# A change to a kernel

A Trainium2 kernel in raw Bass. Each change is traced through the code before it is run; then its result is given, and at the end why.

## The inputs

From the reference program:

~~~python
D_MODEL = 2048
BATCH = 1
SEQ = 256
DEPTH = 2
N_DIFF_HEADS = 8
DIFF_HEAD_DIM = 64
DIFF_V_DIM = 2 * DIFF_HEAD_DIM
ATTN_WIDTH = N_DIFF_HEADS * DIFF_V_DIM
CONV_WIDTH = D_MODEL - ATTN_WIDTH
CONV_K = 3
IN_PROJ_WIDTH = 3 * ATTN_WIDTH + 3 * CONV_WIDTH
D_FF = -(-8 * D_MODEL // (3 * 256)) * 256
ROPE_THETA = 10000.0
EPS = 1e-6
Q_BLOCK = 128
kernel_name = 'hybrid_diffattn_shortconv_encoder'
_drawn_inputs = setup_inputs
def setup_inputs(seed: int = 0) -> dict:
    key = jax.random.key(seed)
    ks = jax.random.split(key, 15)
    f32 = jnp.float32
    nrm = lambda k, shape, s: jax.random.normal(k, shape, f32) * s
    return {
        'x': nrm(ks[0], (BATCH, SEQ, D_MODEL), 1.0),
        'norm_mix': 1.0 + nrm(ks[1], (DEPTH, D_MODEL), 0.02),
        'w_in': nrm(ks[2], (DEPTH, D_MODEL, IN_PROJ_WIDTH), D_MODEL ** -0.5),
        'lambda_q1': nrm(ks[3], (DEPTH, DIFF_HEAD_DIM), 0.1),
        'lambda_k1': nrm(ks[4], (DEPTH, DIFF_HEAD_DIM), 0.1),
        'lambda_q2': nrm(ks[5], (DEPTH, DIFF_HEAD_DIM), 0.1),
        'lambda_k2': nrm(ks[6], (DEPTH, DIFF_HEAD_DIM), 0.1),
        'subln': 1.0 + nrm(ks[7], (DEPTH, DIFF_V_DIM), 0.02),
        'conv_w': nrm(ks[8], (DEPTH, CONV_K, CONV_WIDTH), CONV_K ** -0.5),
        'w_out': nrm(ks[9], (DEPTH, D_MODEL, D_MODEL), D_MODEL ** -0.5),
        'norm_ffn': 1.0 + nrm(ks[10], (DEPTH, D_MODEL), 0.02),
        'w_gate': nrm(ks[11], (DEPTH, D_MODEL, D_FF), D_MODEL ** -0.5),
        'w_up': nrm(ks[12], (DEPTH, D_MODEL, D_FF), D_MODEL ** -0.5),
        'w_down': nrm(ks[13], (DEPTH, D_FF, D_MODEL), D_FF ** -0.5),
        'norm_final': 1.0 + nrm(ks[14], (D_MODEL,), 0.02),
    }
def setup_inputs(seed=0):
    import zlib
    import numpy as np
    out = dict(_drawn_inputs(seed))
    spreads = {}
    factors = {'subln': 4.078, 'norm_ffn': 3.237, 'norm_final': 2.782}
    for name, (base, spread) in spreads.items():
        noise = np.random.default_rng([zlib.crc32(name.encode()), seed]).standard_normal(out[name].shape)
        drawn = base * np.exp(spread * noise) if base else spread * noise
        out[name] = __import__('jax').numpy.asarray(drawn.astype(out[name].dtype))
    for name, factor in factors.items():
        out[name] = (out[name] * factor).astype(out[name].dtype)
    return out
~~~

## The kernel

This version passes the check below. Parts that the changes do not touch are left out, as marked.

~~~python
import math
import numpy as np
from concourse import mybir
import concourse.bass as bass
F32 = mybir.dt.float32
F32R = mybir.dt.float32r
BF16 = mybir.dt.bfloat16
ALU = mybir.AluOpType
ACT = mybir.ActivationFunctionType
AX_X = mybir.AxisListType.X
P = 128
S = 256
QT = S // P
DM = 2048
DEPTH = 2
HEADS = 8
HD = 64
# ... lines 18 to 20 left out
EPS = 1e-6
THETA = 10000.0
KT = DM // P
FT = FF // P
CT = CW // P
COLS = 512
BT = COLS // P
NCH = DM // COLS
UNIT_KT = 2
LOAD_KT = 2 * UNIT_KT
NRAW = 4
NSPLIT = 4
# ... lines 33 to 38 stand in the diff
NGU = 2 * FF // COLS
NORMS = 2 * DEPTH + 1
# ... lines 41 to 46 left out
class Block:
    def __init__(self, plan, layer, name, i, by_tokens, units):
        self.layer, self.name, self.i = layer, name, i
        self.by_tokens, self.units = by_tokens, units
        self.tiles = QT if by_tokens else BT
        self.unit0, self.tile0, self.low0 = plan.units, plan.tiles, plan.lows
# ... lines 53 to 57 left out
    def slot(self, k):
        return (self.unit0 + k) % NSPLIT
    def raw(self, k):
        return (self.unit0 + k) // 2 % NRAW, (self.unit0 + k) % 2
    def landed(self, k):
# ... lines 63 to 65 left out
class Plan:
    def __init__(self):
        self.units = self.tiles = self.lows = self.taken = 0
        self.blocks = []
        self.by = {}
        for layer in range(DEPTH):
            for name, n, by_tokens, units in (("qk", NQK, False, UNITS), ("v", NV, True, UNITS),
                                              ("gate", 3 * NG, False, UNITS), ("out", NCH, True, UNITS),
                                              ("gu", NGU, True, UNITS), ("down", NCH, True, DUNITS)):
                for i in range(n):
                    b = Block(self, layer, name, i, by_tokens, units)
                    self.by[layer, name, i] = b
                    self.blocks.append(b)
    def owner(self, unit):
# ... lines 80 to 86 stand in the diff
    end = nc.sbuf_top
    place = [start]
    def at(name, shape, dtype, offset):
        return nc.alloc_sbuf_tensor_at(name, shape, dtype, offset=offset)
    def put(name, shape, dtype):
        offset = place[0]
        size = 2 if dtype == BF16 else 4
        place[0] = offset + -(-int(np.prod(shape[1:])) * size // 32) * 32
        assert place[0] <= end, (name, place[0], end)
        return at(name, shape, dtype, offset)
    raw = put("raw", [P, NRAW, LOAD_KT, COLS], F32)
    whi = put("whi", [P, NSPLIT, UNIT_KT, COLS], F32R)
    wlo = put("wlo", [P, NSPLIT, UNIT_KT, COLS], F32R)
    resid = put("resid", [P, QT, DM], F32)
    xg_at = place[0]
    xg = put("xg", [P, KT, 2 * S], F32R)
# ... lines 103 to 105 left out
    ev = put("ev", [P, BT, S], F32)
    rms_bc = put("rms_bc", [P, S], F32)
    unused_squares = put("unused_squares", [P, COLS], BF16)
# ... lines 109 to 116 stand in the diff
    neg_lam = put("neg_lam", [P, DEPTH], F32)
    sub_gain = put("sub_gain", [P, DEPTH], F32)
    neg_max = put("neg_max", [P, 2 * QT], F32)
    exp_sum = put("exp_sum", [P, 2 * QT], F32)
    exp_inv = put("exp_inv", [P, 2 * QT], F32)
    o_sq = put("o_sq", [P, QT], F32)
    o_ms = put("o_ms", [P, QT], F32)
    o_rms = put("o_rms", [P, QT], F32)
    spot = [shared]
    def share(name, shape, dtype):
        offset = spot[0]
        spot[0] = offset + int(np.prod(shape[1:])) * 4
# ... lines 129 to 139 stand in the diff
    q_hi = share("q_hi", [P, S], F32R)
    k_hi = share("k_hi", [P, S], F32R)
# ... lines 142 to 146 left out
    q_scaled = at("q_scaled", [P, S], F32, swapped_at + 8 * S)
    lam_at = swapped_at - 4 * KT * 2 * S
    lambdas = at("lambdas", [P, DEPTH, 2, 2, HD], F32, lam_at)
    lam_prod = at("lam_prod", [P, DEPTH * 2, HD], F32, lam_at + 4 * DEPTH * 4 * HD)
# ... lines 151 to 156 stand in the diff
    TURN = bank[6]
    MIX = bank[7]
    XT = [bank[4 + i] for i in range(BT)]
# ... lines 160 to 171 stand in the diff
    tile_done = sem("tile_done")
    unit_taken = sem("unit_taken")
    x_turned = sem("x_turned")
    rms_spread = sem("rms_spread")
    scores_done = sem("scores_done")
    turned = sem("turned")
# ... lines 178 to 183 stand in the diff
    lam_exped = sem("lam_exped")
    silu_done = sem("silu_done")
# ... lines 186 to 190 left out
    wt_copied = sem("wt_copied")
    o_squared = sem("o_squared")
# ... lines 193 to 198 stand in the diff
    lam_step = sem("lam_step")
    xg_ready = sem("xg_ready")
# ... lines 201 to 204 left out
    rope_step = sem("rope_step")
    rope_done = sem("rope_done")
# ... lines 207 to 220 left out
    o_ms_ready = sem("o_ms_ready")
    o_rms_ready = sem("o_rms_ready")
    gated = sem("gated")
    lo_bits = lambda ap: ap.bitcast(F32)
    def over_tiles(ap):
        return ap.unsqueeze(1).to_broadcast([P, BT, S])
    def cols_of(c):
        return slice(COLS * c, COLS * (c + 1))
# ... lines 229 to 232 left out
    w_in_v = w_in.rearrange("l (t p) n -> p l t n", p=P)
    w_out_v = w_out.rearrange("l (t p) n -> p l t n", p=P)
    w_gate_v = w_gate.rearrange("l (t p) n -> p l t n", p=P)
    w_up_v = w_up.rearrange("l (t p) n -> p l t n", p=P)
    w_down_v = w_down.rearrange("l (t p) n -> p l t n", p=P)
    with nc.Block() as block:
# ... lines 239 to 247 stand in the diff
                if number >= NRAW and half == 0:
                    sp.wait_ge(weights_ready, 2 * (number - NRAW) + 2)
                layer = blk.layer
                if blk.name == "gu":
                    src, t = (w_gate_v, w_up_v)[half], UNIT_KT * (k - half)
                    sp.dma_start(raw[:, slot, :, half * S:(half + 1) * S],
                                 src[:, layer, t:t + LOAD_KT, blk.i * S:(blk.i + 1) * S]
                                 ).then_inc(raw_landed[slot][half], 16)
                    return
                src, first = {"qk": (w_in_v, 0), "v": (w_in_v, NQK), "gate": (w_in_v, NQK + NV),
                              "out": (w_out_v, 0), "down": (w_down_v, 0)}[blk.name]
                t = UNIT_KT * k
# ... lines 260 to 270 stand in the diff
                sp.dma_start(out[0, P * q:P * (q + 1), 0:DM // 2], resid[:, q, 0:DM // 2]).then_inc(stored, 16)
            sp.wait_ge(stored, 16 * QT)
        @block.gpsimd
        def _(pool):
            def rms(norm):
                pool.wait_ge(ms_ready, norm + 1)
                pool.tensor_tensor(rms_tok[:], mean_sq[:], neg_half[:], ALU.pow).then_inc(rms_ready, 1)
# ... lines 278 to 289 stand in the diff
                scale = q_scale[:].to_broadcast([P, S])
                pool.tensor_tensor(q_scaled[:], q, scale, ALU.mult).then_inc(stage_step, 1)
                pool.tensor_tensor(q_hi[:], q, scale, ALU.mult).then_inc(stage_step, 1)
                pool.tensor_copy(k_hi[:], k).then_inc(stage_step, 1)
                pool.wait_ge(stage_step, 3 * n + 3)
                pool.tensor_tensor(q_lo[:], q_scaled[:], lo_bits(q_hi[:]), ALU.subtract)
# ... lines 296 to 310 stand in the diff
                else:
                    rms(0)
                for c in range(NQK):
                    swap(layer, c)
                pool.wait_ge(rope_done, layer * NQK + NQK)
# ... lines 316 to 335 left out
        def _(act):
            def split(blk, first, last):
                for k in range(first, last):
                    unit = blk.unit0 + k
                    slot, half = blk.raw(k)
                    if blk.name != "gu":
                        act.wait_ge(raw_landed[slot][half], blk.landed(k))
                    elif half == 0:
                        act.wait_ge(raw_landed[slot][0], blk.landed(k))
                        act.wait_ge(raw_landed[slot][1], blk.landed(k))
                    if unit >= NSPLIT:
                        prior, i = plan.owner(unit - NSPLIT)
                        if i == prior.units - 1:
                            act.wait_ge(tile_done, prior.tile0 + prior.tiles)
                        else:
                            act.wait_ge(unit_taken, prior.taken0 + i + 1)
                    act.activation(whi[:, blk.slot(k)], raw[:, slot, half * UNIT_KT:(half + 1) * UNIT_KT, :],
                                   ACT.Copy).then_inc(hi_ready, 1)
            def low_halves(blk, ev_free=None):
                if ev_free is not None:
                    act.wait_ge(ev_free[0], ev_free[1])
                for j in range(BT):
                    act.wait_ge(tile_done, blk.tile0 + j + 1)
                    act.activation(ev[:, j, :], bank[blk.bank(j)][:, S:2 * S], ACT.Copy).then_inc(low_copied, 1)
# ... lines 360 to 367 stand in the diff
                    if before > 0:
                        act.wait_ge(squared, before)
# ... lines 370 to 386 stand in the diff
                    tap = layer * (3 * CT) + (C_CONV + CT + BT * u + j)
                    act.wait_ge(z_ready, layer * CT + (BT * u + j + 1))
                    act.activation(ev[:, j, :], gates[:, CT + BT * u + j, :], ACT.Copy, scale=consts[:, tap:tap + 1]
                                   ).then_inc(conv_mid, 1)
            def conv_out(layer, u, first=0, last=BT):
                for j in range(first, last):
                    act.wait_ge(gated, layer * CT + (BT * u + j + 1))
                    act.activation(mixed[:, HEADS + BT * u + j, 0:S], ev[:, j, :], ACT.Copy).then_inc(conv_hi, 1)
# ... lines 395 to 405 left out
            def hidden_out(layer, g):
                for i in range(2):
                    t = 2 * g + i
                    act.wait_ge(hidden_turned, layer * FT + t + 1)
                    act.activation(hidden[:, t, 0:S], XT[t % BT][:, 0:S], ACT.Copy).then_inc(hidden_hi, 1)
            def exps(layer, h):
                act.wait_ge(max_ready, (layer * HEADS + h) * 2 + 2)
                for m in range(2):
                    for q in range(QT):
                        c = m * QT + q
                        last = act.activation(probs[:, m, q, :], SCORE[m][:, S * q:S * (q + 1)], ACT.Exp,
                                              bias=neg_max[:, c:c + 1], accum_out=exp_sum[:, c:c + 1])
                last.then_inc(probs_done, 1)
            def copy_weights(layer, h):
                act.wait_ge(turned, layer * HEADS + (h + 1))
                act.activation(wt[:].rearrange("p k q -> p (k q)"), TURN[:], ACT.Copy).then_inc(wt_copied, 1)
            def head_squares(layer, h):
                act.wait_ge(heads_mixed, layer * HEADS + (h + 1))
                for q in range(QT):
# ... lines 425 to 430 stand in the diff
                               ).then_inc(o_hi, 1)
# ... lines 432 to 450 stand in the diff
                    split(blk, 2, 4)
                    normed(mix, NCH - 1)
                    split(blk, 4, UNITS)
                if layer > 0:
                    act.wait_ge(tile_done, at_block[layer, "qk", 0].tile0)
                act.dma_start(cos_r[:], tables_d[0]).then_inc(tables_landed, 16)
                act.dma_start(sin_r[:], tables_d[1]).then_inc(tables_landed, 16)
                for c in range(1, NQK):
# ... lines 459 to 465 stand in the diff
                blk = at_block[layer, "v", 0]
                split(blk, 0, 2)
                low_halves(at_block[layer, "qk", NQK - 1])
# ... lines 469 to 476 left out
                for b in range(3 * NG):
# ... lines 478 to 488 left out
                    if b == 3 * NG - 1:
                        conv(layer, 0)
# ... lines 491 to 501 stand in the diff
                low_halves(at_block[layer, "gate", 3 * NG - 1], (conv_ready, layer * CT + BT))
                split(blk, 2, 4)
# ... lines 504 to 532 left out
                for d in range(1, NCH):
                    blk = at_block[layer, "down", d]
                    split(blk, 0, 2)
                    if layer == DEPTH - 1 and d == 1:
                        act.wait_ge(tile_done, at_block[layer, "down", 0].tile0)
                        act.dma_start(final_gain[:], gain_d).then_inc(gain_landed, 16)
# ... lines 539 to 544 left out
            for q in range(QT):
                act.wait_ge(rms_ready, 2 * DEPTH + q + 1)
                act.wait_ge(gained, QT * (NCH - 1) + q + 1)
# ... lines 548 to 550 left out
                act.dma_start(out[0, P * q:P * (q + 1), DM // 2:DM], resid[:, q, DM // 2:DM]).then_inc(stored_2, 16)
            act.wait_ge(stored_2, 16 * QT)
        @block.vector
        def _(dve):
            def split(blk, first, last):
                for k in range(first, last):
                    slot, half = blk.raw(k)
                    dve.wait_ge(hi_ready, blk.unit0 + k + 1)
                    dve.tensor_tensor(wlo[:, blk.slot(k)], raw[:, slot, half * UNIT_KT:(half + 1) * UNIT_KT, :],
                                      lo_bits(whi[:, blk.slot(k)]), ALU.subtract).then_inc(weights_ready, 1)
            def sums(blk, qk_block=None):
                for j in range(BT):
                    dst = ev[:, j, :] if qk_block is None else qk[:, qk_block * BT + j, :]
                    dve.wait_ge(low_copied, blk.low0 + j + 1)
                    dve.tensor_tensor(dst, bank[blk.bank(j)][:, 0:S], ev[:, j, :], ALU.add).then_inc(bank_free, 1)
            def rotate(layer, c):
# ... lines 567 to 589 stand in the diff
                    g = gain_column(norm, t)
                    dve.wait_ge(xg_hi, norm * KT + t + 1)
                    dve.scalar_tensor_tensor(xg[:, t, S:2 * S], XT[i][:, 0:S], consts[:, g:g + 1],
                                             lo_bits(xg[:, t, 0:S]), ALU.mult, ALU.subtract).then_inc(xg_ready, 1)
            def norm_sums(norm):
                dve.wait_ge(squared, (norm + 1) * QT * NCH)
                dve.reduce_sum(mean_sq[:], sq_sum[:], AX_X).then_inc(ms_step, 1)
                dve.wait_ge(ms_step, norm + 1)
                dve.tensor_scalar(mean_sq[:], mean_sq[:], 1.0 / DM, EPS, ALU.mult, ALU.add).then_inc(ms_ready, 1)
# ... lines 599 to 601 left out
            def scale_tables(layer):
                dve.wait_ge(tables_landed, layer * 32 + 32)
                dve.wait_ge(rms_copied, layer + 1)
                dve.tensor_tensor(cos_r[:], cos_r[:], rms_bc[:], ALU.mult).then_inc(tables_ready, 1)
                dve.tensor_tensor(sin_r[:], sin_r[:], rms_bc[:], ALU.mult).then_inc(tables_ready, 1)
                dve.tensor_tensor(rms2_bc[:], rms_bc[:], rms_bc[:], ALU.mult).then_inc(tables_ready, 1)
            def v_out(layer, i):
                blk = at_block[layer, "v", i]
                dve.wait_ge(rms_ready, 2 * layer + 1)
                for q in range(QT):
                    dve.wait_ge(tile_done, blk.tile0 + q + 1)
                    dve.tensor_scalar(v_tok[:, q, cols_of(i)], bank[blk.bank(q)][:], rms_tok[:, q:q + 1], None,
                                      ALU.mult).then_inc(bank_free, 1)
            def gate_out(layer, g, scale):
                blk = at_block[layer, "gate", g]
                for j in range(BT):
                    dve.wait_ge(bank_free, blk.tile0 + j + 1)
                    dve.tensor_tensor(gates[:, g * BT + j, :], ev[:, j, :], scale[:], ALU.mult).then_inc(gate_stored, 1)
# ... lines 620 to 638 left out
            def conv_low(layer, u, first=0, last=BT):
                for j in range(first, last):
                    t = HEADS + BT * u + j
                    dve.wait_ge(conv_hi, layer * CT + (BT * u + j + 1))
                    dve.tensor_tensor(mixed[:, t, S:2 * S], ev[:, j, :], lo_bits(mixed[:, t, 0:S]), ALU.subtract
                                      ).then_inc(conv_ready, 1)
# ... lines 645 to 680 left out
            def hidden_products(layer, g):
# ... lines 682 to 684 left out
                for q in range(QT):
                    dve.wait_ge(silu_done, (layer * NGU + g) * QT + q + 1)
                    dve.scalar_tensor_tensor(ev[:, QT + q, :], bank[blk.bank(q)][:, S:2 * S], rms_tok[:, q:q + 1],
                                             ev[:, q, :], ALU.mult, ALU.mult).then_inc(bank_free, 1)
            def hidden_low(layer, g):
                for i in range(2):
                    t = 2 * g + i
                    dve.wait_ge(hidden_hi, layer * FT + t + 1)
                    dve.tensor_tensor(hidden[:, t, S:2 * S], XT[t % BT][:, 0:S], lo_bits(hidden[:, t, 0:S]),
                                      ALU.subtract).then_inc(hidden_ready, 1)
            def lam_products():
                dve.wait_ge(lam_landed, 16)
                dve.tensor_tensor(lam_prod[:].rearrange("p (l m) d -> p l m d", l=DEPTH), lambdas[:, :, :, 0, :],
                                  lambdas[:, :, :, 1, :], ALU.mult).then_inc(lam_step, 1)
                dve.wait_ge(lam_step, 1)
                dve.reduce_sum(lam_sum[:], lam_prod[:], AX_X).then_inc(lam_step, 1)
            def lam_values():
                for l in range(DEPTH):
                    lam_init = 0.8 - 0.6 * math.exp(-0.3 * l)
                    dve.tensor_scalar(sub_gain[:, l:l + 1], consts[:, C_SUB + l:C_SUB + l + 1], 1.0 - lam_init, None,
                                      ALU.mult).then_inc(set_up, 1)
                dve.wait_ge(lam_exped, 1)
                for l in range(DEPTH):
                    dve.tensor_tensor(lam_dif[:, l:l + 1], lam_exp[:, 2 * l + 1:2 * l + 2],
                                      lam_exp[:, 2 * l:2 * l + 1], ALU.subtract).then_inc(lam_step, 1)
                for l in range(DEPTH):
                    lam_init = 0.8 - 0.6 * math.exp(-0.3 * l)
                    dve.wait_ge(lam_step, 3 + l)
                    dve.tensor_scalar(neg_lam[:, l:l + 1], lam_dif[:, l:l + 1], lam_init, None, ALU.subtract
                                      ).then_inc(set_up, 1)
            def final_gains(c):
                dve.wait_ge(gain_landed, 16)
                for q in range(QT):
                    at_c = resid[:, q, cols_of(c)]
                    dve.wait_ge(squared, 2 * DEPTH * QT * NCH + QT * c + q + 1)
                    dve.tensor_tensor(at_c, at_c, final_gain[:, cols_of(c)], ALU.mult).then_inc(gained, 1)
# ... lines 721 to 733 stand in the diff
                    split(blk, 0, 2)
                    add_residual(at_block[layer - 1, "down", NCH - 1])
# ... lines 736 to 741 left out
                    split(blk, 7, UNITS)
                    scale_tables(layer)
# ... lines 744 to 758 stand in the diff
                    if layer == 0 and c == 3:
                        lam_values()
# ... lines 761 to 767 stand in the diff
                split(blk, 0, 2)
                v_out(layer, 0)
# ... lines 770 to 796 left out
                conv_neighbours(layer, 0)
                split(blk, 4, 6)
# ... lines 799 to 808 stand in the diff
                split(blk, 2, 3)
# ... lines 810 to 854 left out
            for q in range(QT):
# ... lines 856 to 858 left out
                dve.wait_ge(squared, 2 * DEPTH * QT * NCH + QT * (NCH - 1) + q + 1)
# ... lines 860 to 869 left out
        def _(pe):
            def unit_there(blk, k):
                pe.wait_ge(weights_ready, blk.unit0 + k + 1)
# ... lines 873 to 881 stand in the diff
                    w = {j: slice(P * j, P * (j + 1)) for j in js}
# ... lines 883 to 889 stand in the diff
                                pe.matmul(b[j][:], whi[:, blk.slot(k), i, w[j]], moving[:, kt, :], start=(kt == 0),
                                          stop=False, skip_group_check=True)
                            for j in js:
                                done = pe.matmul(b[j][:, 0:S], wlo[:, blk.slot(k), i, w[j]], moving[:, kt, 0:S],
# ... lines 894 to 900 stand in the diff
                    unit_there(blk, k)
                for q in range(QT):
# ... lines 903 to 905 left out
                    for k in ks:
                        for i in range(UNIT_KT):
# ... lines 908 to 915 left out
                            done = pe.matmul(b[:], x_lo, w_hi, start=False, stop=final)
                        if final:
                            done.then_inc(tile_done, 1)
                        elif q == QT - 1:
                            done.then_inc(unit_taken, 1)
# ... lines 921 to 933 stand in the diff
                    t = BT * c + i
                    if c > 0:
                        pe.wait_ge(xg_ready, norm * KT + t - BT + 1)
                    for q in range(QT):
                        done = pe.transpose(XT[i][:, P * q:P * (q + 1)], resid[:, q, P * t:P * (t + 1)], ident[:])
                    done.then_inc(x_turned, 1)
            def spread_rms(layer):
                pe.wait_ge(rms_ready, 2 * layer + 1)
                pe.wait_ge(xg_ready, (2 * layer + 1) * KT)
                for q in range(QT):
                    done = pe.matmul(RMS[:, P * q:P * (q + 1)], rms_tok[:, q:q + 1].to_broadcast([P, P]), ident[:],
                                     start=True, stop=True)
                done.then_inc(rms_spread, 1)
            def scores(layer, h):
# ... lines 948 to 952 left out
                for q in range(QT):
                    for i, (q_part, k_part) in enumerate(parts):
                        for m in range(2):
                            rows = slice(HD * m, HD * (m + 1))
                            done = pe.matmul(SCORE[m][:, S * q:S * (q + 1)], q_part[rows, P * q:P * (q + 1)],
                                             k_part[rows, :], start=(i == 0), stop=(i == len(parts) - 1))
                done.then_inc(scores_done, 1)
            def turn_weights(layer, h):
                n = layer * HEADS + h
                pe.wait_ge(w_step, 6 * n + 6)
                for k in range(QT):
                    for q in range(QT):
                        done = pe.transpose(TURN[:, S * k + P * q:S * k + P * (q + 1)],
                                            probs[:, 0, q, P * k:P * (k + 1)], ident[:])
                done.then_inc(turned, 1)
            def mix(layer, h):
# ... lines 969 to 974 left out
                for q in range(QT):
                    for k in range(QT):
                        done = pe.matmul(MIX[:, P * q:P * (q + 1)], wt[:, k, P * q:P * (q + 1)],
                                         v_tok[:, k, h * P:(h + 1) * P], start=(k == 0), stop=(k == QT - 1))
                done.then_inc(heads_mixed, 1)
            def turn_head(layer, h):
                pe.wait_ge(o_scaled, (layer * HEADS + h + 1) * QT)
                for q in range(QT):
                    done = pe.transpose(MIX[:, S + P * q:S + P * (q + 1)], o_tok[:, q, :], ident[:])
                done.then_inc(heads_turned, 1)
            def turn_hidden(layer, g):
# ... lines 986 to 988 left out
                for i in range(2):
                    for q in range(QT):
                        done = pe.transpose(XT[(2 * g + i) % BT][:, P * q:P * (q + 1)],
                                            ev[:, QT + q, P * i:P * (i + 1)], ident[:])
                    done.then_inc(hidden_turned, 1)
# ... lines 994 to 1013 stand in the diff
                    products(blk, [0, 1], xg)
                    turn_x(mix_norm, NCH - 1)
                    for k in range(2, UNITS - 2):
# ... lines 1017 to 1019 left out
                    normed_there(mix_norm, UNITS - 1)
                    products(blk, [UNITS - 2, UNITS - 1], xg)
# ... lines 1022 to 1028 stand in the diff
                    products(blk, [UNITS - 2, UNITS - 1], xg)
                blk = at_block[layer, "v", 0]
                for k in range(UNITS):
# ... lines 1032 to 1096 left out
                for d in range(NCH):
                    blk = at_block[layer, "down", d]
                    final = layer == DEPTH - 1 and d == NCH - 1
                    for k in range(DUNITS - FINAL_UNITS if final else DUNITS):
                        if d == 0:
                            pe.wait_ge(hidden_ready, layer * FT + UNIT_KT * (k + 1))
# ... lines 1103 to 1111 left out
def kernel(x, norm_mix, w_in, lambda_q1, lambda_k1, lambda_q2, lambda_k2, subln, conv_w, w_out, norm_ffn,
           w_gate, w_up, w_down, norm_final):
    import concourse.bacc as bacc
    from concourse.bass_utils import run_bass_kernel_spmd
    arr = np.ascontiguousarray
# ... lines 1117 to 1122 stand in the diff
    lam = arr(np.broadcast_to(lam[None], (P,) + lam.shape))
    gain = arr(np.broadcast_to(np.asarray(norm_final)[None], (P, DM)))
    half = HD // 2
    inv = np.float32(THETA) ** (-np.arange(0, HD, 2, dtype=np.float32) / np.float32(HD))
    ang = np.arange(S, dtype=np.float32)[None, :] * inv[np.arange(P) % half][:, None]
# ... lines 1128 to 1134 stand in the diff
            for n, a in ins.items()]
    out = nc.dram_tensor("out_dram", (1, S, DM), F32, kind="ExternalOutput").ap()
    build_program(nc, *args, out)
    r = run_bass_kernel_spmd(nc, [{f"{n}_dram": a for n, a in ins.items()}], core_ids=[0])
    return r.results[0]["out_dram"]
~~~

## The check

Each version is built for the chip and then run in the instruction-level simulator with its race detector on. The run must end, and the outputs must be finite and agree with the reference within bounds. A version can fail by a data race, a semaphore race, a deadlock, NaN or inf, wrong values, a read of memory that it has not written, or a refusal by the build. The simulator fills memory that was never written with NaN and refuses most reads of bytes that still belong to an earlier tile.

## Change 1, to the kernel above

~~~diff
--- before.py
+++ after.py
@@ -33,6 +33,7 @@
 FINAL_UNITS = NSPLIT - 1
 UNITS = KT // UNIT_KT
 DUNITS = FT // UNIT_KT
+FIRST_UNITS = 4
 NQK = 2 * AW // COLS
 NV = AW // COLS
 NG = CW // COLS
@@ -80,7 +81,7 @@
         for b in self.blocks:
             if unit < b.unit0 + b.units:
                 return b, unit - b.unit0
-def build_program(nc, x, w_in, w_out, w_gate, w_up, w_down, consts_d, lambdas_d, tables_d, ident_d, gain_d, out):
+def build_program(nc, x, x_t_d, w_in, w_out, w_gate, w_up, w_down, consts_d, lambdas_d, tables_d, ident_d, gain_d, out):
     plan = Plan()
     at_block = plan.by
     start = -(-nc.sbuf_base // 32) * 32
@@ -109,8 +110,8 @@
     consts = put("consts", [P, N_CONST], F32)
     ident = put("ident", [P, P], F32)
     neg_half = put("neg_half", [P, QT], F32)
-    eps = put("eps", [P, QT], F32)
     q_scale = put("q_scale", [P, 1], F32)
+    table_loaded = put("table_loaded", [P, 1], F32)
     sq_sum = put("sq_sum", [P, QT, NCH], F32)
     mean_sq = put("mean_sq", [P, QT], F32)
     rms_tok = put("rms_tok", [P, QT], F32)
@@ -129,11 +130,14 @@
         assert spot[0] <= shared_end, name
         return at(name, shape, dtype, offset)
     qk = share("qk", [P, 2 * HEADS, S], F32)
+    gates_at = spot[0]
     gates = share("gates", [P, 2 * CT, S], F32)
     v_tok = share("v_tok", [P, QT, AW], F32)
     mixed = share("mixed", [P, KT, 2 * S], F32R)
     swapped_at = spot[0]
     swapped = share("swapped", [P, BT, S], F32)
+    swapped_2 = at("swapped_2", [P, BT, S], F32, gates_at)
+    swaps = [swapped, swapped_2]
     cos_r = share("cos_r", [P, S], F32)
     sin_r = share("sin_r", [P, S], F32)
     rms2_bc = share("rms2_bc", [P, S], F32)
@@ -151,6 +155,7 @@
     lam_sum = at("lam_sum", [P, DEPTH * 2], F32, lam_at + 4 * DEPTH * 6 * HD)
     lam_exp = at("lam_exp", [P, DEPTH * 2], F32, lam_at + 4 * DEPTH * 6 * HD + 32)
     lam_dif = at("lam_dif", [P, DEPTH], F32, lam_at + 4 * DEPTH * 6 * HD + 64)
+    x_t = at("x_t", [P, KT, S], F32, gates_at)
     final_gain = at("final_gain", [P, DM], F32, xg_at)
     bank = [nc.alloc_psum_tensor(f"bank{i}", [P, COLS], F32) for i in range(8)]
     SCORE = [bank[4], bank[5]]
@@ -160,12 +165,14 @@
     RMS = bank[6]
     sem = nc.alloc_semaphore
     raw_landed = [[sem(f"raw_landed{i}_{half}") for half in range(2)] for i in range(NRAW)]
-    x_landed = [sem(f"x_landed{k}") for k in range(UNITS)]
+    first_half_landed = [sem(f"first_half_landed{k}") for k in range(FIRST_UNITS)]
+    x_t_landed = [sem(f"x_t_landed{k}") for k in range(UNITS)]
+    x_landed = [sem(f"x_landed{q}") for q in range(QT)]
     ident_landed = sem("ident_landed")
     consts_landed = sem("consts_landed")
     lam_landed = sem("lam_landed")
     tables_landed = sem("tables_landed")
-    swap_landed = sem("swap_landed")
+    swap_landed = [sem(f"swap_landed{i}") for i in range(2)]
     gain_landed = sem("gain_landed")
     stored = sem("stored")
     stored_2 = sem("stored_2")
@@ -178,6 +185,7 @@
     heads_mixed = sem("heads_mixed")
     heads_turned = sem("heads_turned")
     hi_ready = sem("hi_ready")
+    first_half_hi = sem("first_half_hi")
     low_copied = sem("low_copied")
     xg_hi = sem("xg_hi")
     squared = sem("squared")
@@ -193,6 +201,7 @@
     o_hi = sem("o_hi")
     out_ready_2 = sem("out_ready_2")
     weights_ready = sem("weights_ready")
+    first_half_ready = sem("first_half_ready")
     bank_free = sem("bank_free")
     set_up = sem("set_up")
     warm_set = sem("warm_set")
@@ -239,9 +248,14 @@
         @block.sync
         def _(sp):
             x_v = x.rearrange("o (q p) n -> p (o q) n", p=P)
-            def load_x(k):
-                at_k = slice(UNIT_KT * P * k, UNIT_KT * P * (k + 1))
-                sp.dma_start(resid[:, :, at_k], x_v[:, :, at_k]).then_inc(x_landed[k], 16)
+            def load_x_t(k):
+                tiles = slice(UNIT_KT * k, UNIT_KT * (k + 1))
+                sp.dma_start(x_t[:, tiles, :], x_t_d[:, tiles, :]).then_inc(x_t_landed[k], 16)
+            def load_by_tile(k):
+                slot, half = k // 2, k % 2
+                for i, landed in ((0, first_half_landed[k]), (1, raw_landed[slot][half])):
+                    sp.dma_start(raw[:, slot, UNIT_KT * half + i, :], w_in_v[:, 0, UNIT_KT * k + i, cols_of(0)]
+                                 ).then_inc(landed, 16)
             def load(blk, k):
                 number, half = (blk.unit0 + k) // 2, k % 2
                 slot = number % NRAW
@@ -260,11 +274,22 @@
                 t = OUT_ORDER[t] if blk.name == "out" else t
                 sp.dma_start(raw[:, slot, UNIT_KT * half:UNIT_KT * (half + 1), :],
                              src[:, layer, t:t + UNIT_KT, cols_of(first + blk.i)]).then_inc(raw_landed[slot][half], 16)
+            first, second = plan.blocks[:2]
+            for k in range(FIRST_UNITS):
+                load_x_t(k)
+                load_by_tile(k)
+            for k in range(FIRST_UNITS, UNITS):
+                load_x_t(k)
+                load(first, k)
+            for k in range(UNITS // 2):
+                load(second, k)
             sp.dma_start(ident[:], ident_d).then_inc(ident_landed, 16)
-            for blk in plan.blocks:
+            for q in range(QT):
+                sp.dma_start(resid[:, q, :], x_v[:, q, :]).then_inc(x_landed[q], 16)
+            for k in range(UNITS // 2, UNITS):
+                load(second, k)
+            for blk in plan.blocks[2:]:
                 for k in range(blk.units):
-                    if blk.unit0 == 0:
-                        load_x(k)
                     load(blk, k)
             for q in range(QT):
                 sp.wait_ge(out_ready, q + 1)
@@ -278,12 +303,12 @@
             def swap(layer, c):
                 blk = at_block[layer, "qk", c]
                 pool.wait_ge(bank_free, blk.tile0 + BT)
-                if layer * NQK + c > 0:
-                    pool.wait_ge(rope_done, layer * NQK + c)
+                if layer * NQK + c > 1:
+                    pool.wait_ge(rope_done, layer * NQK + c - 1)
                 for r in range(4):
-                    pool.dma_start(swapped[32 * r:32 * r + 32],
+                    pool.dma_start(swaps[c % 2][32 * r:32 * r + 32],
                                    qk[32 * (r ^ 1):32 * (r ^ 1) + 32, c * BT:(c + 1) * BT, :]
-                                   ).then_inc(swap_landed, 16)
+                                   ).then_inc(swap_landed[c % 2], 16)
             def stage(layer, h):
                 q, k = qk[:, h, :], qk[:, h + HEADS, :]
                 n = layer * HEADS + h
@@ -296,15 +321,13 @@
                 pool.tensor_tensor(k_lo[:], k, lo_bits(k_hi[:]), ALU.subtract).then_inc(staged, 1)
             def head_rms(layer, h):
                 n = layer * HEADS + h
-                pool.wait_ge(o_squared, n + 1)
-                pool.tensor_tensor(o_ms[:], o_sq[:], eps[:], ALU.add).then_inc(o_ms_ready, 1)
                 pool.wait_ge(o_ms_ready, n + 1)
                 pool.tensor_tensor(o_rms[:], o_ms[:], neg_half[:], ALU.pow).then_inc(o_rms_ready, 1)
             def gate(layer, u):
                 for j in range(BT):
                     pool.wait_ge(conv_step, layer * (2 * CT) + (2 * BT * u + BT + j + 1))
                     pool.tensor_tensor(ev[:, j, :], ev[:, j, :], gates[:, BT * u + j, :], ALU.mult).then_inc(gated, 1)
-            pool.wait_ge(set_up, 3)
+            pool.wait_ge(set_up, 2)
             for layer in range(DEPTH):
                 if layer > 0:
                     rms(2 * layer)
@@ -360,8 +383,7 @@
             def squares(norm, c):
                 for q in range(QT):
                     if norm == 0:
-                        act.wait_ge(x_landed[2 * c], 16)
-                        act.wait_ge(x_landed[2 * c + 1], 16)
+                        act.wait_ge(x_landed[q], 16)
                     else:
                         act.wait_ge(bank_free, chunk_source(norm, c).tile0 + q + 1)
                     before = norm * QT * NCH + QT * c + q
@@ -370,17 +392,21 @@
                     act.activation(unused_squares[:], resid[:, q, cols_of(c)], ACT.Square,
                                    accum_out=sq_sum[:, q, c:c + 1]).then_inc(squared, 1)
             def first_normed(k):
-                for i in range(UNIT_KT):
-                    t = UNIT_KT * k + i
+                act.wait_ge(x_t_landed[k], 16)
+                for t in range(UNIT_KT * k, UNIT_KT * (k + 1)):
                     g = gain_column(0, t)
-                    act.wait_ge(x_turned, t + 1)
-                    act.activation(xg[:, t, 0:S], XT[t % BT][:, 0:S], ACT.Copy, scale=consts[:, g:g + 1]
-                                   ).then_inc(xg_hi, 1)
+                    act.activation(xg[:, t, 0:S], x_t[:, t, :], ACT.Copy, scale=consts[:, g:g + 1]).then_inc(xg_hi, 1)
+            def split_by_tile(k):
+                slot, half = k // 2, k % 2
+                act.wait_ge(first_half_landed[k], 16)
+                act.activation(whi[:, k, 0], raw[:, slot, UNIT_KT * half, :], ACT.Copy).then_inc(first_half_hi, 1)
+                act.wait_ge(raw_landed[slot][half], 16)
+                act.activation(whi[:, k, 1], raw[:, slot, UNIT_KT * half + 1, :], ACT.Copy).then_inc(hi_ready, 1)
             def normed(norm, c):
                 for i in range(BT):
                     t = BT * c + i
                     g = gain_column(norm, t)
-                    act.wait_ge(x_turned, norm * KT + t + 1)
+                    act.wait_ge(x_turned, (norm - 1) * KT + t + 1)
                     act.activation(xg[:, t, 0:S], XT[i][:, 0:S], ACT.Copy, scale=consts[:, g:g + 1]).then_inc(xg_hi, 1)
             def conv(layer, u):
                 for j in range(BT):
@@ -425,6 +451,8 @@
                     last = act.activation(o_tok[:, q, :], MIX[:, P * q:P * (q + 1)], ACT.Square,
                                           scale=(2 * HD) ** -0.5, accum_out=o_sq[:, q:q + 1])
                 last.then_inc(o_squared, 1)
+                act.wait_ge(o_squared, layer * HEADS + (h + 1))
+                act.activation(o_ms[:], o_sq[:], ACT.Copy, bias=EPS).then_inc(o_ms_ready, 1)
             def head_out(layer, h):
                 act.wait_ge(heads_turned, layer * HEADS + (h + 1))
                 act.activation(mixed[:, h, 0:S], MIX[:, S:2 * S], ACT.Copy, scale=sub_gain[:, layer:layer + 1]
@@ -432,19 +460,20 @@
             def gates_stored(layer, n):
                 return gate_stored, layer * (2 * CT) + n
             act.dma_start(consts[:], consts_d).then_inc(consts_landed, 16)
-            act.dma_start(lambdas[:], lambdas_d).then_inc(lam_landed, 16)
+            act.wait_ge(set_up, 2)
+            act.activation(table_loaded[:], q_scale[:], ACT.Copy)
             for layer in range(DEPTH):
                 mix, ffn = 2 * layer, 2 * layer + 1
                 blk = at_block[layer, "qk", 0]
                 if layer == 0:
                     act.wait_ge(consts_landed, 16)
-                    for k in range(UNITS):
+                    for k in range(FIRST_UNITS):
+                        first_normed(k)
+                        split_by_tile(k)
+                    for k in range(FIRST_UNITS, UNITS):
                         first_normed(k)
                         split(blk, k, k + 1)
-                        if k == 2:
-                            squares(0, 0)
-                        elif k in (3, 5, 7):
-                            squares(0, k // 2)
+                    act.dma_start(lambdas[:], lambdas_d).then_inc(lam_landed, 16)
                 else:
                     split(blk, 0, 2)
                     squares(mix, NCH - 1)
@@ -459,7 +488,13 @@
                     blk = at_block[layer, "qk", c]
                     split(blk, 0, 2)
                     low_halves(at_block[layer, "qk", c - 1])
-                    split(blk, 2, UNITS)
+                    if layer == 0 and c == 1:
+                        for n in range(NCH):
+                            split(blk, 2 + n, 3 + n)
+                            squares(mix, n)
+                        split(blk, 2 + NCH, UNITS)
+                    else:
+                        split(blk, 2, UNITS)
                     if layer == 0 and c == 2:
                         act.wait_ge(lam_step, 2)
                         act.activation(lam_exp[:], lam_sum[:], ACT.Exp).then_inc(lam_exped, 1)
@@ -491,11 +526,11 @@
                     split(blk, 4, 6)
                     head_squares(layer, h - 1)
                     split(blk, 6, 7)
-                    if b == 3 * NG - 1:
-                        conv_out(layer, 0)
                     exps(layer, h)
                     head_out(layer, h - 1)
                     split(blk, 7, UNITS)
+                    if b == 3 * NG - 1:
+                        conv_out(layer, 0)
                 blk = at_block[layer, "out", 0]
                 split(blk, 0, 2)
                 copy_weights(layer, HEADS - 1)
@@ -567,23 +602,31 @@
                 n = layer * NQK + c
                 tiles = qk[:, c * BT:(c + 1) * BT, :]
                 dve.wait_ge(tables_ready, layer * 3 + 3)
-                dve.wait_ge(swap_landed, n * 64 + 64)
-                dve.tensor_tensor(swapped[:], swapped[:], over_tiles(sin_r[:]), ALU.mult).then_inc(rope_step, 1)
+                dve.wait_ge(swap_landed[c % 2], n // 2 * 64 + 64)
+                other = swaps[c % 2]
+                dve.tensor_tensor(other[:], other[:], over_tiles(sin_r[:]), ALU.mult).then_inc(rope_step, 1)
                 dve.tensor_tensor(tiles, tiles, over_tiles(cos_r[:]), ALU.mult).then_inc(rope_step, 1)
                 dve.wait_ge(rope_step, n * 2 + 2)
-                dve.tensor_tensor(tiles, tiles, swapped[:], ALU.add).then_inc(rope_done, 1)
+                dve.tensor_tensor(tiles, tiles, other[:], ALU.add).then_inc(rope_done, 1)
             def add_residual(blk):
                 for q in range(QT):
                     at_c = resid[:, q, cols_of(blk.i)]
                     dve.wait_ge(tile_done, blk.tile0 + q + 1)
                     dve.tensor_tensor(at_c, bank[blk.bank(q)][:], at_c, ALU.add).then_inc(bank_free, 1)
             def first_low_parts(k):
-                for i in range(UNIT_KT):
-                    t = UNIT_KT * k + i
+                for t in range(UNIT_KT * k, UNIT_KT * (k + 1)):
                     g = gain_column(0, t)
                     dve.wait_ge(xg_hi, t + 1)
-                    dve.scalar_tensor_tensor(xg[:, t, S:2 * S], XT[t % BT][:, 0:S], consts[:, g:g + 1],
+                    dve.scalar_tensor_tensor(xg[:, t, S:2 * S], x_t[:, t, :], consts[:, g:g + 1],
                                              lo_bits(xg[:, t, 0:S]), ALU.mult, ALU.subtract).then_inc(xg_ready, 1)
+            def split_by_tile(k):
+                slot, half = k // 2, k % 2
+                dve.wait_ge(first_half_hi, k + 1)
+                dve.tensor_tensor(wlo[:, k, 0], raw[:, slot, UNIT_KT * half, :], lo_bits(whi[:, k, 0]), ALU.subtract
+                                  ).then_inc(first_half_ready, 1)
+                dve.wait_ge(hi_ready, k + 1)
+                dve.tensor_tensor(wlo[:, k, 1], raw[:, slot, UNIT_KT * half + 1, :], lo_bits(whi[:, k, 1]),
+                                  ALU.subtract).then_inc(weights_ready, 1)
             def low_parts(norm, c):
                 for i in range(BT):
                     t = BT * c + i
@@ -721,13 +764,15 @@
             dve.memset(unused_squares[:], 0.0).then_inc(warm_set, 1)
             dve.memset(neg_half[:], -0.5).then_inc(set_up, 1)
             dve.memset(q_scale[:], HD ** -0.5).then_inc(set_up, 1)
-            dve.memset(eps[:], EPS).then_inc(set_up, 1)
             for layer in range(DEPTH):
                 mix, ffn = 2 * layer, 2 * layer + 1
                 blk = at_block[layer, "qk", 0]
                 if layer == 0:
                     dve.wait_ge(consts_landed, 16)
-                    for k in range(UNITS):
+                    for k in range(FIRST_UNITS):
+                        first_low_parts(k)
+                        split_by_tile(k)
+                    for k in range(FIRST_UNITS, UNITS):
                         first_low_parts(k)
                         split(blk, k, k + 1)
                 else:
@@ -744,15 +789,18 @@
                 for c in range(1, NQK):
                     blk = at_block[layer, "qk", c]
                     split(blk, 0, 2)
-                    if layer == 0 and c == 1:
+                    if layer == 0 and c == 2:
                         norm_sums(mix)
                     sums(at_block[layer, "qk", c - 1], c - 1)
                     split(blk, 2, 4)
-                    if layer == 0 and c == 1:
+                    if layer == 0 and c == 2:
                         norm_spread(layer)
                         scale_tables(layer)
                     split(blk, 4, 6)
-                    rotate(layer, c - 1)
+                    if layer > 0:
+                        rotate(layer, c - 1)
+                    elif c > 1:
+                        rotate(layer, c - 2)
                     split(blk, 6, UNITS)
                     if layer == 0 and c == 2:
                         lam_products()
@@ -761,7 +809,10 @@
                 blk = at_block[layer, "v", 0]
                 split(blk, 0, 2)
                 sums(at_block[layer, "qk", NQK - 1], NQK - 1)
-                split(blk, 2, 7)
+                split(blk, 2, 3)
+                if layer == 0:
+                    rotate(layer, NQK - 2)
+                split(blk, 3, 7)
                 rotate(layer, NQK - 1)
                 split(blk, 7, UNITS)
                 blk = at_block[layer, "v", 1]
@@ -799,10 +850,10 @@
                 head_scale(layer, HEADS - 2)
                 row_max(layer, HEADS - 1)
                 split(blk, 6, 7)
-                conv_low(layer, 0)
                 combine(layer, HEADS - 1)
                 split(blk, 7, UNITS)
                 head_low(layer, HEADS - 2)
+                conv_low(layer, 0)
                 blk = at_block[layer, "out", 0]
                 split(blk, 0, 2)
                 sums(at_block[layer, "gate", 3 * NG - 1])
@@ -873,9 +924,10 @@
             def tile_free(blk, j):
                 if blk.tile0 + j >= BT:
                     pe.wait_ge(bank_free, blk.tile0 + j + 1 - BT)
-            def products(blk, ks, moving):
-                for k in ks:
-                    unit_there(blk, k)
+            def products(blk, ks, moving, halves=range(UNIT_KT)):
+                if halves[-1] == UNIT_KT - 1:
+                    for k in ks:
+                        unit_there(blk, k)
                 for pair in range(0, BT, 2):
                     js = (pair, pair + 1)
                     b = {j: bank[blk.bank(j)] for j in js}
@@ -883,7 +935,7 @@
                     if ks[0] == 0:
                         tile_free(blk, pair + 1)
                     for k in ks:
-                        for i in range(UNIT_KT):
+                        for i in halves:
                             kt = UNIT_KT * k + i
                             final = k == blk.units - 1 and i == UNIT_KT - 1
                             for j in js:
@@ -894,7 +946,7 @@
                                                  start=False, stop=final, skip_group_check=True)
                                 if final:
                                     done.then_inc(tile_done, 1)
-                        if pair == BT - 2 and k < blk.units - 1:
+                        if pair == BT - 2 and k < blk.units - 1 and halves[-1] == UNIT_KT - 1:
                             done.then_inc(unit_taken, 1)
             def products_by_tokens(blk, ks, standing, order=range(FT)):
                 for k in ks:
@@ -921,13 +973,6 @@
             def keep_busy(times):
                 for _ in range(times):
                     pe.matmul(bank[BT - 1][:], unused_squares[:, 0:P], unused_squares[:], start=True, stop=True)
-            def first_turn(k):
-                pe.wait_ge(x_landed[k], 16)
-                for i in range(UNIT_KT):
-                    t = UNIT_KT * k + i
-                    for q in range(QT):
-                        done = pe.transpose(XT[t % BT][:, P * q:P * (q + 1)], resid[:, q, P * t:P * (t + 1)], ident[:])
-                    done.then_inc(x_turned, 1)
             def turn_x(norm, c):
                 pe.wait_ge(bank_free, chunk_source(norm, c).tile0 + QT)
                 for i in range(BT):
@@ -994,20 +1039,19 @@
             def normed_there(norm, k):
                 pe.wait_ge(xg_ready, norm * KT + UNIT_KT * (k + 1))
             pe.wait_ge(warm_set, 1)
-            keep_busy(12)
-            pe.wait_ge(ident_landed, 16)
+            keep_busy(13)
             for layer in range(DEPTH):
                 mix_norm, ffn = 2 * layer, 2 * layer + 1
                 blk = at_block[layer, "qk", 0]
                 if layer == 0:
-                    first_turn(0)
-                    keep_busy(8)
-                    first_turn(1)
-                    keep_busy(4)
-                    for k in range(UNITS - 2):
+                    for k in range(FIRST_UNITS):
+                        normed_there(0, k)
+                        pe.wait_ge(first_half_ready, k + 1)
+                        products(blk, [k], xg, halves=[0])
+                        products(blk, [k], xg, halves=[1])
+                    for k in range(FIRST_UNITS, UNITS - 2):
                         normed_there(0, k)
                         products(blk, [k], xg)
-                        first_turn(k + 2)
                     normed_there(0, UNITS - 1)
                     products(blk, [UNITS - 2, UNITS - 1], xg)
                 else:
@@ -1022,7 +1066,8 @@
                 for c in range(1, NQK):
                     blk = at_block[layer, "qk", c]
                     products(blk, [0, 1], xg)
-                    if layer == 0 and c == 1:
+                    if layer == 0 and c == 2:
+                        pe.wait_ge(ident_landed, 16)
                         spread_rms(layer)
                     for k in range(2, UNITS - 2):
                         products(blk, [k], xg)
@@ -1117,6 +1162,7 @@
     def tiled(v):
         v = np.asarray(v)
         return v.reshape(-1, P).T
+    x_t = arr(np.asarray(x)[0].T.reshape(KT, P, S).transpose(1, 0, 2))
     consts = arr(np.concatenate([tiled(norm_mix), tiled(norm_ffn), tiled(conv_w), tiled(subln)], axis=1))
     lam = np.stack([np.stack([np.asarray(lambda_q1), np.asarray(lambda_k1)], 1),
                     np.stack([np.asarray(lambda_q2), np.asarray(lambda_k2)], 1)], 1)
@@ -1128,7 +1174,7 @@
     sign = np.where(np.arange(P) % HD < half, np.float32(-1), np.float32(1))[:, None]
     tables = arr(np.stack([np.cos(ang), np.sin(ang) * sign]).astype(np.float32))
     nc = bacc.Bacc("TRN2", target_bir_lowering=False, num_devices=1)
-    ins = {"x": arr(x), "w_in": arr(w_in), "w_out": arr(w_out), "w_gate": arr(w_gate), "w_up": arr(w_up),
+    ins = {"x": arr(x), "x_t": x_t, "w_in": arr(w_in), "w_out": arr(w_out), "w_gate": arr(w_gate), "w_up": arr(w_up),
            "w_down": arr(w_down), "consts": consts, "lambdas": lam, "tables": tables,
            "ident": np.eye(P, dtype=np.float32), "gain": gain}
     args = [nc.dram_tensor(f"{n}_dram", a.shape, mybir.dt.from_np(a.dtype), kind="ExternalInput").ap()
~~~

### Trace

1. The diff in order.
   - FIRST_UNITS = 4, and a new DRAM argument `x_t_d`.
   - `eps` goes and `table_loaded` comes.
   - `swapped_2` and `x_t` sit at `gates_at`.
   - New semaphores are `first_half_landed`, `x_t_landed`, `x_landed` per q, two `swap_landed`, `first_half_hi` and `first_half_ready`.
   - Load order changes on SP. `swap` and `rotate` alternate buffers.
   - `o_ms` moves from Pool to ACT, and the `set_up` wait drops to 2.
   - `squares` for norm 0 moves to qk block 1. `normed` counts x_turned from norm 1.
   - `conv_out` and `conv_low` move later. norm_sums, spread_rms and rotate of layer 0 move one block later.
   - PE loses first_turn and gains half-unit products.
   - The host builds `x_t`.

2. Arguments and layout. `ins` is ordered x, x_t, w_in, and so on through gain, and the signature has the same order. `x[0].T.reshape(KT, P, S).transpose(1, 0, 2)` puts channel P*t+p, token s at [p, t, s], which is what the transposes gave. `tiled(norm_mix)` uses the same channel split, so the gain column fits.

3. Space. `gates` is 16 tiles of 1 KiB per partition. `x_t` is 16×256×4 = 16384 bytes, exactly that, and `swapped_2` is its first 4096 bytes. `table_loaded` takes the 32 bytes that `eps` gave up. Lambdas sit at the start of `mixed`, 16 KiB below... correction: 4·16·512 = 32 KiB below `swapped_at`, which is the start of `mixed`, and clear of `x_t`.

4. Can swapped_2 overwrite x_t too early? It covers x_t tiles 0 to 3. swap(0,1) waits `bank_free` ≥ tile0+4 = 8, which DVE raises in sums of block 1, during c = 2. `first_low_parts` runs earlier on DVE, and each of its reads waited `xg_hi`, raised by the ACT read. Both readers are finished.

5. First units. ACT waits `x_t_landed[k]` and `first_half_landed[k]`, writes whi[:, k, 0], then waits `raw_landed` 16 and writes whi[:, k, 1]. For k = 0: slot 0, half 0, raw tiles 0 and 1. For k = 3: slot 1, half 1, raw tiles 2 and 3. Each raw_landed still gets 16 for this unit, as before, so later thresholds hold. DVE waits `first_half_hi` ≥ k+1, then `hi_ready` ≥ k+1, and writes the two wlo halves.
   PE waits `xg_ready` ≥ 2(k+1) and `first_half_ready` ≥ k+1, and reads half 0. With halves=[1], `halves[-1]` is 1, so `unit_there` waits weights_ready ≥ k+1 first.

6. Accumulation in PSUM. With halves=[0], k = 0, kt = 0, start is true on all four banks over the whole bank. halves=[1] gives kt = 1 with start false. The only start in each bank comes first, as the Trainium skill's PSUM page asks. `unit_taken` is raised only in the halves=[1] call, once per unit. `tile_done` needs unit 7, which still goes through the ordinary call.

7. Is a raw slot refilled while half 0 is still read? Load of unit 8 waits `weights_ready` ≥ 2. Both half reads of units 0 and 1 precede that increment on DVE, whose queue the skill's TensorE page calls strict FIFO. ACT's reads precede DVE's through first_half_hi and hi_ready. Closed.

8. SP order against a deadlock. SP loads units 0 to 7 and x_t with no waits, then second units 0 to 3 wait weights_ready 2 and 4, then ident and resid, then 6 and 8. Units 0 to 3 need consts, x_t and weights only. Unit 4 on ACT waits unit 0's `unit_taken`, which PE gives without ident. PE's ident wait is in c == 2, so the loop does not form. No PE transpose or spread precedes that wait.

9. squares(0, n) now runs in block 1, waiting `x_landed[q]`. Does it write `unused_squares` while PE's keep_busy reads it? ACT has just done split of unit 10, which waits block 0's unit 6 taken; those matmuls come after keep_busy on PE, and matmuls complete in order. Closed.
   Squared reaches 8 = QT*NCH. DVE's norm_sums in c = 2 waits that; Pool's rms(0) follows; PE after products [0,1] waits rms_ready 1 and xg_ready 16. Those products need bank_free of block 1, from sums(1). DVE does norm_sums and sums(1) before norm_spread, and neither needs the spread. No cycle.
   Later resid writers on DVE follow squared ≥ 8, which lies behind the landed waits.

10. Rotation. NQK = 4. Layer 0 on DVE: c=2 rotate 0, c=3 rotate 1, then v block rotate 2 and 3. swap n waits `rope_done` ≥ n−1, so n=2 waits 1 and n=3 waits 2: the previous user of that buffer, n−2, is done. swap_landed thresholds: n=0,1: 64; n=2,3: 128; n=4,5: 192; n=7: 256. Four DMAs of 16 give 64, and DMAs of n+2 are issued only after rotate n, so no early fill. rotate 2 waits swap 2, whose banks were freed by sums(2) in c=3. In layer 1, rotate c−1 needs swap c−1, issued after sums in the same iteration.
   rotate 0 follows scale_tables in c=2. q_scaled, inside `swapped`, is written after rope_done 4.
   gates is stored by DVE in gate blocks after rotate 3. Closed.

11. o_ms. ACT waits o_squared, then a Copy activation with an immediate bias EPS; the skill allows an immediate bias. Is `o_ms` rewritten before Pool's pow read it? ACT reaches head_squares(h) after head_out(h−1), which waits heads_turned, behind o_scaled and o_rms_ready in the printed chain; the body of head_scale is left out. o_ms_ready rises once per head, as before.

12. set_up. neg_half and q_scale give 2, and Pool and ACT wait 2. lam_values adds four more, so the total falls from 7 to 6. Any other wait on set_up would be in omitted lines; the printed head_out has none. This stays open on unseen code only. `q_scale` is written before table_loaded reads it.

13. x_turned. norm 1 tile t waits t+1, and turn_x for norm 1 is now the first to increment. The xg_ready base norm*KT still holds, since norm 0 still gives 16.

14. conv_out after split 7. ACT: exps, head_out, split 7, conv_out. DVE: combine, split 7, head_low, conv_low. conv_low waits conv_hi, and nothing ACT meets before conv_out is printed as needing conv_ready. low_halves of the last gate block comes later, waiting conv_ready, so `ev` is kept. Pool's `gate` call site is left out; its printed input is conv_step, which does not depend on conv_out.
    lambdas now load after block 0; lam_products waits 16 in c=2.

15. Weighing. No printed line breaks. The riskiest new access is the swapped_2 DMA over x_t, closed by bank_free ≥ 8 behind xg_hi. The residual doubt is an omitted set_up wait. The forecast is that it passes.

Verdict before the run: it passes the check (chance of passing: 85 in 100).

### Result

The version passed the check. It also gave the right result on a Trainium2 chip.

## Why change 1 passed

A near version failed with a semaphore race:

~~~text
SemaphoreRace: DVE (I-5213) waits for semaphore $126 swap_landed >= 64, which can be met by Pool (I-1299) (incremented it to 16), Pool (I-1300) (incremented it to 32), Pool (I-1301) (incremented it to 48), Pool (I-1302) (incremented it to 64) and also by Pool (I-1304) (incremented it to 80), Pool (I-1305) (incremented it to 96), Pool (I-1306) (incremented it to 112), Pool (I-1307) (incremented it to 128): on hardware the wait may pass after either.
~~~

From that version to this one:

~~~diff
--- before.py
+++ after.py
@@ -173,5 +173,5 @@
     lam_landed = sem("lam_landed")
     tables_landed = sem("tables_landed")
-    swap_landed = sem("swap_landed")
+    swap_landed = [sem(f"swap_landed{i}") for i in range(2)]
     gain_landed = sem("gain_landed")
     stored = sem("stored")
@@ -309,5 +309,5 @@
                     pool.dma_start(swaps[c % 2][32 * r:32 * r + 32],
                                    qk[32 * (r ^ 1):32 * (r ^ 1) + 32, c * BT:(c + 1) * BT, :]
-                                   ).then_inc(swap_landed, 16)
+                                   ).then_inc(swap_landed[c % 2], 16)
             def stage(layer, h):
                 q, k = qk[:, h, :], qk[:, h + HEADS, :]
@@ -603,5 +603,5 @@
                 tiles = qk[:, c * BT:(c + 1) * BT, :]
                 dve.wait_ge(tables_ready, layer * 3 + 3)
-                dve.wait_ge(swap_landed, n * 64 + 64)
+                dve.wait_ge(swap_landed[c % 2], n // 2 * 64 + 64)
                 other = swaps[c % 2]
                 dve.tensor_tensor(other[:], other[:], over_tiles(sin_r[:]), ALU.mult).then_inc(rope_step, 1)
~~~

The easiest place to break is the overlap of two swaps. With `if layer * NQK + c > 1`, swap 1 waits no `rope_done`, so its four DMAs can be in flight beside swap 0's. Two buffers, `swaps[c % 2]`, make that safe for the data but not for the count.

In the near version both swaps raise one `swap_landed`. The message shows it: DVE's wait for 64 can be met by Pool I-1299 to I-1302, which take it to 64. I-1304 to I-1307, which take it to 128, can also meet it. Those are likely swap 0 and swap 1. The rule comes from the message. The Trainium skill's DMA page gives the same reason: DMAs finish piecewise, so two in flight on one semaphore can fill each other's count.

Here `swap_landed[c % 2]` gives each buffer its own count, and `n // 2 * 64 + 64` asks for 64, 128, 192 and 256. The next swap on the same semaphore is n+2. It waits `rope_done` of at least n+1, which rotate n raises after its own wait passed. No later increment can therefore meet an earlier wait.

`swapped_2` over `x_t` is held by `bank_free` of 8 in swap 1, which DVE raises after its `x_t` reads.

The trace in hindsight. The forecast was right. Step 10 decided it: it gave the thresholds and "DMAs of n+2 are issued only after rotate n, so no early fill", the very point on which the near version failed. Step 15 ranked `swapped_2` over `x_t` as riskiest, while the near run shows the swap count was the tight place; both were closed. Steps 11, 12 and 14 rested partly on left-out lines: the body of `head_scale`, other waits on `set_up`, and the `gate` call site. The pass settles those doubts for the checker's run, and the chip's right result agrees. The trace did not follow layer 1's `swapped_2` against layer 0's readers of `gates`; the pass found no race there.

To carry over. When a change lets a second group of DMAs start before the first group's consumer has passed its wait, check that each group in flight has its own semaphore, or that every wait on a shared one asks for the total of the groups in flight on it. Then recount each wait's threshold on that semaphore and check that its next group is issued only after that wait has passed or after the increments that it counts have all arrived.
